# A change to a kernel

A Trainium2 kernel in Tile. Each change is traced through the code before it is run; then its result is given, and at the end why.

## The inputs

From the reference program:

~~~python
D_MODEL = 1024
BATCH = 1
SEQ = 512
DEPTH = 1
HEAD_DIM = 64
D_ATTN = D_MODEL // 2
D_RWKV = D_MODEL - D_ATTN
D_MIX = D_ATTN + D_RWKV
N_ATTN_HEADS = D_ATTN // HEAD_DIM
N_RWKV_HEADS = D_RWKV // HEAD_DIM
DILATED_BRANCHES = ((128, 1), (512, 4), (2048, 16))
Q_BLOCK = 128
LORA_DECAY = 32
LORA_AAA = 32
LORA_MV = 32
LORA_GATE = 96
D_FF = 4 * D_MODEL
NORM_EPS = 1e-6
GN_EPS = 64e-5
N_SHIFT = 3 * D_RWKV + LORA_DECAY + LORA_AAA + LORA_GATE
N_COLS_FIRST = 3 * D_ATTN + N_SHIFT
N_COLS_REST = N_COLS_FIRST + LORA_MV
N_ATTN_HEADS_2 = 8
ATTN_WIDTH = N_ATTN_HEADS_2 * HEAD_DIM
POOL_WIDTH = D_MODEL - ATTN_WIDTH
POOL_WINDOWS = (2, 4, 8, 16)
N_POOL_GROUPS = len(POOL_WINDOWS)
POOL_GROUP = POOL_WIDTH // N_POOL_GROUPS
IN_WIDTH = 3 * ATTN_WIDTH + POOL_WIDTH
MOBA_BLOCK = 256
MOBA_TOPK = 3
QUERY_CHUNK = 32
D_FF_2 = 4 * D_MODEL
EPS = 1e-6
_drawn_inputs = setup_inputs
def setup_inputs(seed=0):
    out = dict(first_inputs(seed))
    for name, value in second_inputs(seed + 1).items():
        if name != "x":
            out[name + "_2"] = value
    return out
def setup_inputs(seed=0):
    import zlib
    import numpy as np
    out = dict(_drawn_inputs(seed))
    spreads = {}
    factors = {'decay_up': 4.921,
     'aaa_a0': 3.62,
     'gn_w': 3.133,
     'gn_b': 8.0,
     'norm_mix_2': 7.107,
     'pool_scale_2': 21.851,
     'norm_mlp_2': 19.055,
     'norm_final_2': 7.401}
    for name, (base, spread) in spreads.items():
        noise = np.random.default_rng([zlib.crc32(name.encode()), seed]).standard_normal(out[name].shape)
        drawn = base * np.exp(spread * noise) if base else spread * noise
        out[name] = __import__('jax').numpy.asarray(drawn.astype(out[name].dtype))
    for name, factor in factors.items():
        out[name] = (out[name] * factor).astype(out[name].dtype)
    return out
~~~

## The kernel

This version passes the check below. Parts that the changes do not touch are left out, as marked.

~~~python
import math
from contextlib import ExitStack
import concourse.bass as bass
import concourse.tile as tile
from concourse import mybir
from concourse._compat import with_exitstack
from concourse.masks import make_identity
F32 = mybir.dt.float32
F32R = mybir.dt.float32r
BF = mybir.dt.bfloat16
I32 = mybir.dt.int32
AF = mybir.ActivationFunctionType
OP = mybir.AluOpType
AX = mybir.AxisListType
S, D, DA, DFF = 512, 1024, 512, 4096
NT = S // 128
KD = D // 128
H, HD = 8, 64
C = 64
NCH = S // C
DECAY = math.exp(-0.5)
BIG = 1.0e30
@with_exitstack
def kernel_body(
    ctx, tc, x, norm_mix_pre, norm_mix_post, norm_ffn_pre, norm_ffn_post, w_in_first, mu_shift,
    attn_out_gain, decay_w0, decay_up, aaa_a0, aaa_up, gate_up, k_k, k_a, r_k, gn_w, gn_b, w_out,
    w_ffn_up, w_ffn_down, norm_mix_2, w_in_2, w_pool_2, pool_scale_2, w_out_2, norm_mlp_2, w_up_2,
    w_down_2, norm_final_2, out, dbg=None,
):
    nc = tc.nc
    const = ctx.enter_context(tc.tile_pool(name="const", bufs=1))
    sb = ctx.enter_context(tc.tile_pool(name="sb", bufs=1))
    ps = ctx.enter_context(tc.tile_pool(name="ps", bufs=8, space=bass.MemoryType.PSUM))
    ctx.enter_context(tc.manual_schedule())
    def b8(shape, dt, name):
        return sb.tile(shape, dt, tag="b8", bufs=16, name=name)
    def t2(shape, name, dt=F32):
        return sb.tile(shape, dt, tag="t2", bufs=16, name=name)
    def t4(shape, name):
        return sb.tile(shape, F32, tag="t4", bufs=2, name=name)
    def small(w, name):
        return sb.tile([128, w], F32, tag="small", bufs=10, name=name)
    def tiny(name):
        return sb.tile([128, 2], F32, tag="tiny", bufs=16, name=name)
    def pt(shape, name):
        return ps.tile(shape, F32, tag="p", name=name)
    def dump(name, ap):
        if dbg is not None and name in dbg:
            nc.sync.dma_start(dbg[name], ap)
    clock = {"PE": 0.0, "V": 0.0, "A": 0.0, "G": 0.0, "D": 0.0}
    there = {}
    def at(x, eng=None):
        if isinstance(x, (tuple, list)):
            return max((at(y, eng) for y in x), default=0.0)
        if not isinstance(x, bass.AP):
            return 0.0
        t, by = there.get(x.tensor.name, (0.0, eng))
        return t + (0.06 if by == eng else 0.2)
    def ran(eng, dst, reads, cost, after=0.0):
        t = max(clock[eng], at(reads, eng), clock["PE"] - 1.0 if eng != "PE" else 0.0)
        clock[eng] = t + cost
        for d in dst:
            there[d.tensor.name] = t + cost + after, eng
    def lead(eng, t):
        return max(0.0, clock[eng] - t - clock["PE"])
    class Engine:
        RATE = {"V": (0.07, 960), "A": (0.09, 1200), "G": (0.06, 460)}
        def __init__(self, eng, real):
            self.eng, self.real = eng, real
        def __getattr__(self, name):
            f = getattr(self.real, name)
            def call(*args, **kw):
                aps = [x for x in list(args) + list(kw.values()) if isinstance(x, bass.AP)]
                dst = [kw.get("out", aps[0])] + ([kw["accum_out"]] if "accum_out" in kw else [])
                n = math.prod(aps[0].shape[1:])
                fixed, rate = self.RATE[self.eng]
                if name in ("memset", "tensor_copy", "tensor_scalar", "iota"):
                    rate *= 2
                ran(self.eng, dst, aps[1:], fixed + n / rate)
                return f(*args, **kw)
            return call
    V, A, G = Engine("V", nc.vector), Engine("A", nc.scalar), Engine("G", nc.gpsimd)
    def dma(dst, src):
        ran("D", [dst], [src], math.prod(dst.shape) / 9e4, 2.0)
        nc.sync.dma_start(dst, src)
    queue, side = [], []
    owed = [0.0]
    def bg(*gens):
        queue.append([[g, 0.0] for g in gens])
    def fork(gen):
        if not queue:
            queue.append([])
        queue[0].append([gen, 0.0])
    def step(task, group):
        try:
            x = next(task[0])
            task[1] = 0.0 if x is None else clock["PE"] + x if isinstance(x, (int, float)) else at(x)
        except StopIteration:
            group.remove(task)
    def pull(n=1, other=0.0):
        while queue and not queue[0]:
            queue.pop(0)
        some = False
        if queue:
            for task in list(queue[0]):
                if n > 0 and task[1] <= clock["PE"]:
                    step(task, queue[0])
                    some = True
                    n -= 1
        owed[0] += other
        while owed[0] >= 1.0:
            owed[0] -= 1.0
            some = beside() or some
        return some
    def beside():
        if side and side[0][1] <= clock["PE"]:
            step(side[0], side)
            return True
        return False
    def alone(other=1.0):
        if not pull(2, other):
            t = [task[1] for task in (queue[0] if queue else []) + side[:1]]
            clock["PE"] = max(clock["PE"] + 0.05, min(t, default=0.0))
    def drain():
        while queue:
            alone(0.0)
    def mm(o, a, b, **kw):
        m, n = math.prod(a.shape[1:]), math.prod(b.shape[1:])
        cost = max(n, 128) / 2400 if a.dtype == F32R else max(0.022, (4 if a.shape[0] > 64 else 2) * n / 2400)
        ran("PE", [o], [a, b], cost)
        nc.tensor.matmul(o, a, b, **kw)
    def tr(o, a):
        ran("PE", [o], [a], 0.107)
        nc.tensor.transpose(o, a, ident)
    RAW, WB = 3, 2
# ... lines 136 to 138 left out
    def w_load():
        j = done["load"]
        if j < len(plan):
            src, shape = plan[j]
            r = sb.tile(shape, F32, tag="raw", bufs=RAW, name="raw")
            dma(r, src)
            raws[j] = r
            done["load"] += 1
    def w_split():
        j = done["split"]
        if j < len(plan):
            shape = plan[j][1]
            h = sb.tile(shape, F32R, tag="wh", bufs=WB, name="wh")
            l = sb.tile(shape, F32R, tag="wl", bufs=WB, name="wl")
            r = raws.pop(j)
            A.copy(h, r)
            splitter[done["split"] % len(splitter)].tensor_tensor(l, r, h.bitcast(F32), op=OP.subtract)
            parts[j] = (h, l)
            done["split"] += 1
            w_load()
    def w_next():
        i = done["use"]
        while done["split"] < min(len(plan), i + WB):
            w_split()
        done["use"] += 1
        return parts.pop(i)
    def p_cols(w, c0, n=128):
        plan.append((w[:, c0:c0 + n].rearrange("(k p) c -> p k c", p=128), [128, 8, n]))
    def p_rows(w, r0, nr, c0, n):
        plan.append((w[r0:r0 + nr, c0:c0 + n].rearrange("(k p) c -> p k c", p=128), [128, nr // 128, n]))
    ATT_RW, RW_ATT = (0, 1, 2, 3, 4, 5, 6, 7), (4, 5, 6, 7, 0, 1, 2, 3)
    NA = 4
    w1, w2 = w_in_first, w_in_2[0]
    rw_cols = [3072, 3104] + [1536 + i * 512 + ft * 128 for ft in range(4) for i in (1, 0)]
    rw_cols += [2560 + ft * 128 for ft in range(4)]
    for c0 in rw_cols[:NA] + rw_cols:
        p_cols(w1, c0)
    def plan_qkv(w):
        for g in range(4):
            p_rows(w, g * 256, 256, 1024, 512)
        for ft in range(4):
            p_cols(w, ft * 128)
            p_cols(w, 512 + ft * 128)
    plan_qkv(w1)
    def plan_out(w, *orders):
        for ks in orders:
            for k in ks:
                p_rows(w, k * 128, 128, 0, 1024)
    def plan_ffn(wu, wd):
        for half in range(2):
            if half == 0:
                for r in range(2):
                    for m in range(NA):
                        p_cols(wu, m * 128)
            for m in range(NA if half == 0 else 0, 16):
                p_cols(wu, half * 2048 + m * 128)
            for c in range(2):
                for r in range(2 if half and c else 1):
                    for g in range(8):
                        p_rows(wd, half * 2048 + g * 256, 256, c * 512, 512)
# ... lines 199 to 209 left out
    plan_ffn(w_up_2[0], w_down_2[0])
    def mm3(o, lh, ll, rh, rl, first, last, rate=1, other=0.0):
        mm(o, lh, rh, start=first, stop=False)
        pull(rate, other)
        mm(o, lh, rl, start=False, stop=False)
        pull(rate, other)
        mm(o, ll, rh, start=False, stop=last)
        pull(rate, other)
    class Mixed:
        def __init__(self):
            self.p, self.ready = {}, set()
        def alloc(self, q, r):
            self.p[q, r] = b8([128, 2, 4, 256], F32R, "mix")
        def sl(self, q, t, part):
            return self.p[q, t // 2][:, part, :, (t % 2) * 128:(t % 2) * 128 + 128]
        def hi(self, k, a, b):
            return self.sl(k // 4, a // 128, 0)[:, k % 4]
        def lo(self, k, a, b):
            return self.sl(k // 4, a // 128, 1)[:, k % 4]
    class Pair:
        def __init__(self, n, name):
            self.h, self.l = [], []
            for _ in range(n // 4):
                self.h.append(b8([128, 4, 512], F32R, name + "h"))
                self.l.append(b8([128, 4, 512], F32R, name + "l"))
        def sl(self, q, t, part):
            return (self.l if part else self.h)[q][:, :, t * 128:(t + 1) * 128]
        def hi(self, k, a=0, b=512):
            return self.h[k // 4][:, k % 4, a:b]
        def lo(self, k, a=0, b=512):
            return self.l[k // 4][:, k % 4, a:b]
    def rstd_of(ss, w, n, eps):
        v = small(w, "var")
        V.tensor_scalar(v, ss, 1.0 / n, eps, op0=OP.mult, op1=OP.add)
        r = small(w, "rstd")
        G.tensor_tensor(r, v, mhalf[:, :w], op=OP.pow)
        return r
    def transpose_to(src, pair, q, t):
        p = pt([128, 4, 128], "tp")
        for k in range(4):
            tr(p[:, k, :], src[k] if isinstance(src, list) else src[:, k * 128:(k + 1) * 128])
        yield p
        ho, lo = pair.sl(q, t, 0), pair.sl(q, t, 1)
        A.copy(ho, p)
        V.tensor_tensor(lo, p, ho.bitcast(F32), op=OP.subtract)
        yield
    def norm_T(src, gain, pair, t):
        h = t4([128, D], "hn")
        j = t2([128, D], "junk", BF)
        ss = small(1, "ss")
        A.activation(j, src, AF.Square, accum_out=ss)
# ... lines 261 to 267 left out
        for q in range(2):
            yield from transpose_to(h[:, q * 512:(q + 1) * 512], pair, q, t)
    def bcast(src, dst):
        dma(dst, src.partition_broadcast(128))
        return dst
    def two_gains(a, b):
        g = b8([128, 2, D], F32, "gains")
        bcast(a, g[:, 0])
        bcast(b, g[:, 1])
        return [[g[:, i, c * 512:c * 512 + 512] for c in range(2)] for i in range(2)]
    def gain_of(a):
        g = [t2([128, 512], "gain") for _ in range(2)]
        for c in range(2):
            bcast(a[c * 512:c * 512 + 512], g[c])
        return g
    hp = Pair(8, "h")
    xres = [b8([128, 2, 1024], F32, "xres") for _ in range(2)]
    xx = [xres[t // 2][:, t % 2] for t in range(NT)]
    def load_x(t):
        dma(xx[t], x[0, t * 128:(t + 1) * 128, :])
    grow = t4([1, D], "grow")
    dma(grow, norm_mix_pre[0:1])
    load_x(0)
    load_x(1)
# ... lines 292 to 296 left out
    for r, src in ((PW0, decay_w0), (PA0, aaa_a0), (PKK, k_k), (PKA, k_a), (PPS, pool_scale_2)):
        dma(prow[r:r + 4], src[0].rearrange("(a b) -> a b", b=128))
    dma(prow[PRK:PRK + 4], r_k[0].rearrange("(a c) b -> a (c b)", c=2))
    dma(prow[PMU:PMU + 12], mu_shift[0, 0:1536].rearrange("(a b) -> a b", b=128))
    dma(prow[PML:PML + 1], mu_shift[0:1, 1536:1664])
    dma(prow[PML + 1:PML + 2], mu_shift[0:1, 1568:1696])
    mhalf = const.tile([128, 8], F32, name="mhalf")
    G.memset(mhalf, -0.5)
    ones = t2([1, 128], "ones")
    G.memset(ones, 1.0)
    g1 = b8([128, D], F32, "g1")
    for c in range(2):
        p = pt([128, 512], "gain")
        mm(p, ones, grow[:, c * 512:c * 512 + 512], start=True, stop=True)
        V.tensor_copy(g1[:, c * 512:c * 512 + 512], p)
    ident = const.tile([128, 128], F32, name="ident")
    make_identity(nc, ident)
    prm = const.tile([128, NPR], F32, name="prm")
    omu = const.tile([128, 14], F32, name="omu")
    masko = const.tile([128, 128], F32, name="masko")
    ind2 = const.tile([128, 2], F32, name="ind2")
    m1 = const.tile([128, 512], F32, name="m1")
    def col(i):
        return prm[:, i:i + 1]
    def delta_to(d):
        G.iota(d, pattern=[[-1, 512]], base=384, channel_multiplier=1, allow_small_or_imprecise_dtypes=True)
    def constants():
        p = pt([128, 128], "pp")
        nc.tensor.transpose(p[:, :NPR], prow, ident[:NPR, :NPR])
        V.tensor_copy(prm, p[:, :NPR])
        V.tensor_scalar(omu, prm[:, PMU:PMU + 14], -1.0, 1.0, op0=OP.mult, op1=OP.add)
        yield
        G.memset(masko, 1.0)
        for hf in range(2):
            rows = masko[hf * 64:hf * 64 + 64]
            G.affine_select(out=rows[:, 0:64], in_=rows[:, 0:64], pattern=[[1, 64]],
                            compare_op=OP.is_gt, fill=0.0, base=0, channel_multiplier=-1)
            G.affine_select(out=rows[:, 64:128], in_=rows[:, 64:128], pattern=[[1, 64]],
                            compare_op=OP.is_ge, fill=0.0, base=0, channel_multiplier=-1)
        G.memset(ind2, 0.0)
        for par in range(2):
            G.memset(ind2[par * 64:par * 64 + 64, par:par + 1], 1.0)
        yield
        work = b8([128, 4, 512], F32, "count")
        delta, di, cnt, tmp = (work[:, i] for i in range(4))
        di, dm = di.bitcast(I32), tmp.bitcast(I32)
        delta_to(delta)
        V.tensor_copy(di, delta)
        yield work
        V.tensor_scalar(cnt, delta, 128.0, None, op0=OP.is_le)
        yield work
        for d in (4, 16):
            V.tensor_single_scalar(dm, di, d - 1, op=OP.bitwise_and)
            yield work
            V.tensor_copy(tmp, dm)
            yield work
            V.scalar_tensor_tensor(cnt, tmp, 0.0, cnt, op0=OP.is_equal, op1=OP.add)
            yield work
        V.tensor_scalar(m1, cnt, 0.0, BIG, op0=OP.is_equal, op1=OP.mult)
        yield work
        for n in (2, 3):
            V.tensor_scalar(tmp, cnt, float(n), -math.log(n), op0=OP.is_equal, op1=OP.mult)
            yield work
            V.tensor_add(m1, m1, tmp)
            yield work
        V.tensor_scalar(tmp, delta, 0.0, BIG, op0=OP.is_lt, op1=OP.mult)
        yield work
        V.tensor_add(m1, m1, tmp)
        yield work
    def proj_feat(pair, a=0, b=512, rate=1, other=0.0, p=None):
        wh, wl = w_next()
        p = pt([128, 512], "pj") if p is None else p
        for k in range(KD):
            mm3(p[:, a:b], wh[:, k], wl[:, k], pair.hi(k, a, b), pair.lo(k, a, b), k == 0, k == KD - 1,
                rate, other / 3)
        return p
    def proj_tok(pair, rate=1):
        pv = [pt([128, 512], "pv") for _ in range(NT)]
        for g in range(4):
            wh, wl = w_next()
            for kk in range(2):
                k = 2 * g + kk
                for t in range(NT):
                    a, b_ = t * 128, (t + 1) * 128
                    mm3(pv[t], pair.hi(k, a, b_), pair.lo(k, a, b_), wh[:, kk], wl[:, kk], k == 0, k == KD - 1,
                        rate)
        dst = b8([128, 4, 512], F32, "vt")
        for t in range(NT):
            (V.tensor_copy if t % 2 else A.copy)(dst[:, t, :], pv[t])
        return dst
    def proj_halves(pair, n, rate=1):
        ps_ = [pt([128, 512], "pj") for _ in range(n)]
        splitter[:] = [V]
        for a, b in ((0, 256), (256, 512)):
            for p in ps_:
                proj_feat(pair, a, b, rate, p=p)
            if a == 0:
                drain()
        splitter[:] = [V]
        return ps_
    def proj_qk(pair, ft, rate=1, other=0.0):
        q, k = t2([128, 512], "q"), t2([128, 512], "k")
        A.activation(q, proj_feat(pair, rate=rate, other=other), AF.Copy, scale=-0.125)
        A.copy(k, proj_feat(pair, rate=rate, other=other))
        qk[ft] = q, k
    qk = {}
    scanm = t2([128, 512], "scanm")
    G.memset(scanm, 1.0)
    G.memset(scanm.rearrange("p (c t) -> p c t", t=C)[:, :, 0:1], 0.0)
    sxg = const.tile([128, 512], F32, name="sxg")
    bk = [b8([128, 2, 1024], F32, "bk") for _ in range(2)]
    xr = [b8([128, 2, 8, 2, 64], F32, "xr") for _ in range(2)]
    bkt = [b8([128, 4, 4, 128], F32, "bkt") for _ in range(2)]
    pcs = const.tile([128, 4, 8], F32, name="pcs")
    bss = const.tile([128, 4, 8], F32, name="bss")
    nn = const.tile([128, 8, 4], F32, name="nn")
    def ch(ap):
        return ap.rearrange("p (c t) -> p c t", t=C)
    def shift(p, i, name):
        s = t2([128, 512], "sh")
        G.memset(s[:, 0:1], 0.0)
        A.activation(s[:, 1:512], p[:, 0:511], AF.Identity, scale=col(PMU + i))
        V.scalar_tensor_tensor(s, p, omu[:, i:i + 1], s, op0=OP.mult, op1=OP.add)
        return s
    g01 = [norm_T(xx[t], [g1[:, 0:512], g1[:, 512:1024]], hp, t) for t in range(NT)]
    for _ in range(2):
        for g in g01[:2]:
            next(g)
    splitter[:] = [G]
    w_split()
    def second_weight():
        yield hp.h[1]
        w_split()
    bg(g01[0], g01[1], second_weight())
    drain()
    splitter[:] = [V]
    bg(g01[2], g01[3])
    first = proj_halves(hp, NA)
    ups = t4([128, 2, 512], "ups")
    for g in range(4):
        dma(ups[32 * g:32 * g + 32, 0], decay_up[0])
        dma(ups[32 * g:32 * g + 32, 1], aaa_up[0])
    consts = constants()
    next(consts)
    next(consts)
    upq = sb.tile([128, 2, 512], F32R, tag="t4", bufs=2, name="upq")
    tw = shift(first.pop(0), 12, "tw")
    A.activation(tw[0:32], tw[0:32], AF.Tanh)
    ag = shift(first.pop(0), 13, "ag")
    A.activation(sxg, ag, AF.Sigmoid)
    def stacked(z):
        q = t2([128, 512], "zq", F32R)
        for r0 in (0, 64):
            A.copy(q[r0:r0 + 32], z[0:32])
            V.tensor_tensor(q[r0 + 32:r0 + 64], z[0:32], q[0:32].bitcast(F32), op=OP.subtract)
        return q
    tw, ag = stacked(tw), stacked(ag)
    A.copy(upq, ups)
    V.tensor_tensor(upq[64:128], ups[64:128], upq[64:128].bitcast(F32), op=OP.subtract)
    def lora():
        for ft in range(4):
            b = bk[ft // 2][:, ft % 2]
            yield tw, ag, upq
            p = pt([128, 512], "lw")
            mm(p, upq[:, 0, ft * 128:(ft + 1) * 128], tw, start=True, stop=True)
            yield p
            sg = t2([128, 512], "sg")
            A.activation(sg, p, AF.Sigmoid, bias=col(PW0 + ft))
            p = pt([128, 512], "la")
            mm(p, upq[:, 1, ft * 128:(ft + 1) * 128], ag, start=True, stop=True)
            yield p, sg
            V.tensor_tensor_scan(b[:, 512:1024], scanm, sg, 0.0, op0=OP.mult, op1=OP.add)
            A.activation(b[:, 0:512], p, AF.Sigmoid, bias=col(PA0 + ft))
            yield
    def turn(ft, v):
        yield v
        p = pt([128, 4, 128], "vt")
        for t in range(NT):
            tr(p[:, t, :], v[:, t * 128:(t + 1) * 128])
        yield p
        for q in range(2):
            for e in range(2):
                r0 = 64 * e
                A.copy(uv[q][r0:r0 + 64, e::2, :, ft, :],
                       p[r0:r0 + 64, 2 * q:2 * q + 2].rearrange("p t (a v) -> p t a v", a=2))
            yield
    def heads(ft, k, r):
        b = bk[ft // 2][:, ft % 2]
        xa = xr[ft // 2][:, ft % 2]
        hd = b8([128, 4, 512], F32, "hd")
        P, Pi, km, aP = (hd[:, i] for i in range(4))
        yield b
        A.activation(P, b[:, 512:1024], AF.Exp, scale=-DECAY)
        V.tensor_scalar(km, b[:, 0:512], 1.0, col(PKA + ft), op0=OP.subtract, op1=OP.mult)
        k, r = (z() if callable(z) else z for z in (k, r))
        yield k
        sq = t2([128, 512], "sq")
        A.activation(sq, k, AF.Square, scale=col(PKK + ft))
        V.scalar_tensor_tensor(km, km, 1.0, k, op0=OP.add, op1=OP.mult)
        yield
        A.activation(Pi, b[:, 512:1024], AF.Exp, scale=DECAY)
        yield hd
        G.tensor_copy(pcs[:, ft, :], ch(P)[:, :, C - 1])
        G.tensor_tensor(aP, b[:, 0:512], Pi, op=OP.mult)
        bb = b.rearrange("p (c s t) -> p c s t", s=4, t=C)
        yield hd, sq
        V.tensor_tensor(bb[:, :, 0::3], km.rearrange("p (c s t) -> p c s t", s=2, t=C),
                        Pi.rearrange("p (c s t) -> p c s t", s=2, t=C), op=OP.mult)
        sums_ = pt([128, 4, 4], "bsp")
        for t in range(NT):
            mm(sums_[:, t, 2:4], sq[:, t * 128:(t + 1) * 128], ind2, start=True, stop=True)
        yield hd
        V.scalar_tensor_tensor(b.rearrange("p (c s) -> p c s", s=256)[:, :, 64:192],
                               k.rearrange("p (c s) -> p c s", s=128), col(PKK + ft),
                               aP.rearrange("p (c s) -> p c s", s=128), op0=OP.mult, op1=OP.mult)
        yield b
        bp = t4([128, 8, 128], "bp")
        G.tensor_tensor(bp, b.rearrange("p (c s) -> p c s", s=128),
                        pcs[:, ft, :, None].to_broadcast([128, 8, 128]), op=OP.mult)
        yield
        V.scalar_tensor_tensor(xa[:, :, 0, 1:C], ch(k)[:, :, 1:C], col(PKK + ft), ch(P)[:, :, 0:C - 1],
                               op0=OP.mult, op1=OP.mult)
        V.tensor_scalar(xa[:, :, 0, 0:1], ch(k)[:, :, 0:1], col(PKK + ft), None, op0=OP.mult)
        yield r
        rk = sq
        V.scalar_tensor_tensor(rk, r, col(PRK + ft), km, op0=OP.mult, op1=OP.mult)
        yield
        G.tensor_tensor(xa[:, :, 1, :], ch(r), ch(P), op=OP.mult)
        yield rk
        for t in range(NT):
            mm(sums_[:, t, 0:2], rk[:, t * 128:(t + 1) * 128], ind2, start=True, stop=True)
        yield sums_
        V.tensor_copy(bss[:, :, 2 * ft:2 * ft + 2], sums_[:, :, 0:2])
        V.tensor_copy(nn[:, ft::4, :], sums_[:, :, 2:4].rearrange("p t a -> p a t"))
        for q in range(2):
            yield bp
            p = pt([128, 4, 128], "bt")
            for c in range(4):
                tr(p[:, c, :], bp[:, 4 * q + c, :])
            yield p
            A.copy(bkt[q][:, :, ft, :], p)
    scr_n = nc.dram_tensor("scr_n", (2, 8, 8, 32), F32, kind="Internal").ap()
    scr_g = nc.dram_tensor("scr_g", (64, 64, 64), F32, kind="Internal").ap()
    scr_t = nc.dram_tensor("scr_t", (64, 32, 32), F32, kind="Internal").ap()
    scr_q = nc.dram_tensor("scr_q", (2, 64, 32, 32), F32, kind="Internal").ap()
    bg(lora())
    for ft in range(4):
        if first:
            z = [lambda p=p, i=i: shift(p, i * 4, "kr") for p, i in zip(first, (1, 0))]
            first = []
        else:
            z = [shift(proj_feat(hp), i * 4 + ft, "kr") for i in (1, 0)]
        (fork if ft % 2 else bg)(heads(ft, *z))
        if ft == 0:
            fork(consts)
    uv = [b8([128, 4, 2, 4, 64], F32, "uv") for _ in range(2)]
    for q in range(2):
        for c in range(4):
            r0 = 64 if c % 2 == 0 else 0
            G.memset(uv[q][r0:r0 + 64, c], 0.0)
    def attention(vt, mask, finish, lag=(2, 4)):
        units = [(ft, i, a) for ft in range(4) for i in range(NT) for a in range(2)]
        sc, pT, pvs, den, mxs = {}, {}, {}, {}, {}
        def scores(u):
            ft, i, a = units[u]
            n, r0 = (i + 1) * 128, a * 64
            if a == 0:
                den[ft, i], mxs[ft, i] = tiny("den"), tiny("max")
            p = pt([128, 512], "sc")
            mm(p[:, :n], qk[ft][0][r0:r0 + 64, i * 128:i * 128 + 128], qk[ft][1][r0:r0 + 64, 0:n],
               start=True, stop=True)
            s = t2([128, 512], "s")
            V.tensor_tensor_reduce(s[:, :n], p[:, :n], mask(2 * ft + a)[:, 512 - n:], 1.0, 3.0e38,
                                   op0=OP.add, op1=OP.min, accum_out=mxs[ft, i][:, a:a + 1])
            A.activation(s[:, :n], s[:, :n], AF.Exp, bias=mxs[ft, i][:, a:a + 1], scale=-1.0,
                         accum_out=den[ft, i][:, a:a + 1])
            sc[u] = s
        def trans(u):
            ft, i, a = units[u]
            s = sc.pop(u)
            p = pt([128, 4, 128], "ptp")
            for j in range(i + 1):
                tr(p[:, j, :], s[:, j * 128:(j + 1) * 128])
            pT[u] = t2([128, 4, 128], "pT")
            (A.copy if a else V.tensor_copy)(pT[u][:, :i + 1], p[:, :i + 1])
        def values(u):
            ft, i, a = units[u]
            if a == 0:
                pvs[0] = pt([128, 2, 64], "pv")
            t, h = pT.pop(u), 2 * ft + a
            for j in range(i + 1):
                mm(pvs[0][:, a, :], t[:, j, :], vt[:, j, h * 64:h * 64 + 64], start=(j == 0), stop=(j == i))
            if a == 1:
                rden = tiny("rden")
                V.reciprocal(rden, den.pop((ft, i)))
                o = qk[ft][0][:, i * 128:(i + 1) * 128].rearrange("p (a v) -> p a v", a=2)
                V.tensor_tensor(o, pvs.pop(0), rden[:, :, None].to_broadcast([128, 2, 64]), op=OP.mult)
                return finish(i) if ft == 3 else None
        fin, wait = [], []
        def finishing():
            if fin and at(wait) <= clock["PE"]:
                wait[:] = [next(fin[0], 0)]
                if wait[0] == 0:
                    fin.pop(0)
        for u in range(len(units) + lag[1]):
            if u < len(units):
                while units[u][0] not in qk:
                    yield 0.2
                yield qk[units[u][0]]
# ... lines 606 to 610 left out
            if lag[1] <= u:
                yield pT[u - lag[1]]
                f = values(u - lag[1])
                if f is not None:
                    fin.append(f)
        while fin:
            yield wait[:]
            finishing()
    mx = Mixed()
    def fin1(i):
# ... lines 621 to 626 left out
        s1 = small(1, "s1")
        V.tensor_reduce(s1, ss, axis=AX.X, op=OP.add)
        r = rstd_of(s1, 1, 512, 1e-6)
        yield r
        for k in range(4):
            V.scalar_tensor_tensor(o[:, k], qk[k][0][:, sl], r, vecs["ag"][:, k * 128:(k + 1) * 128],
                                   op0=OP.mult, op1=OP.mult)
        of = o.rearrange("p f v -> p (f v)")
        dump("at%d" % i, of)
        yield o
        yield from turned(i, [o[:, k] for k in range(4)])
    def fin2(i):
        yield from turned(i, [qk[k][0][:, i * 128:(i + 1) * 128] for k in range(4)])
    def turned(i, src):
        if i % 2 == 0:
            mx.alloc(0, i // 2)
        yield src
        yield from transpose_to(src, mx, 0, i)
        mx.ready.add((0, i))
    om = []
    def unit(ft, par, c):
        return om[c // 2][:, (c % 2) * 8 + par * 4 + ft, :]
    def chunk_products():
        p = pt([32, 128], "n2")
        tr(p, nn.rearrange("p h t -> p (h t)"))
        n2 = t2([32, 128], "n2s")
        V.tensor_scalar(n2, p, 1e-24, None, op0=OP.max)
        for b_ in range(2):
            dma(scr_n[b_].rearrange("h (t c) s -> (h t) c s", c=2),
                n2.rearrange("p (c b s) -> p c b s", c=2, b=2)[:, :, b_])
        for c in range(NCH):
            if c % 2 == 0:
                om.append(b8([128, 16, 128], F32, "om"))
            for par in range(2):
                r0 = par * 64
                p = pt([128, 4, 128], "o")
                for ft in range(4):
                    mm(p[:, ft, :], bk[ft // 2][r0:r0 + 64, ft % 2, c * 128:(c + 1) * 128],
                       xr[ft // 2][r0:r0 + 64, ft % 2, c].rearrange("p a t -> p (a t)"), start=True, stop=True)
                u0 = (c % 2) * 8 + par * 4
                V.tensor_tensor(om[c // 2][:, u0:u0 + 4, :], p,
                                masko[:, None, :].to_broadcast([128, 4, 128]), op=OP.mult)
                yield
            rb = 64 * (1 - c % 2)
            dma(scr_g[c:64:8].rearrange("u s t -> s u t"),
                om[c // 2][rb:rb + 64, (c % 2) * 8:(c % 2) * 8 + 8, 0:64])
        dump("om", om[0])
    def inverse():
        dd = small(32, "dd")
        dma(dd, scr_n.rearrange("b h c s -> (b h c) s"))
        gin = t4([128, 32, 32], "gin")
        for b_ in range(2):
            r0 = 32 * b_
            dma(gin[64 * b_:64 * b_ + 64], scr_g[:, r0:r0 + 32, r0:r0 + 32])
        ti = t4([128, 32, 32], "ti")
        G.memset(ti, 0.0)
        yield dd, gin
        rd = small(32, "rd")
        V.reciprocal(rd, dd)
        V.tensor_copy(ti.rearrange("p a b -> p (a b)")[:, 0::33], rd)
        V.tensor_tensor(gin, gin, rd[:, None, :].to_broadcast([128, 32, 32]), op=OP.mult)
        yield gin
        for j in range(31):
            ni, ncol = 31 - j, j + 1
            o = t2([128, ni, ncol], "outer")
            V.tensor_tensor(o, gin[:, j, j + 1:, None].to_broadcast([128, ni, ncol]),
                            ti[:, j:j + 1, 0:ncol].to_broadcast([128, ni, ncol]), op=OP.mult)
            V.tensor_tensor(ti[:, j + 1:, 0:ncol], ti[:, j + 1:, 0:ncol], o, op=OP.subtract)
            yield lead("V", 1.0)
        dma(scr_t, ti[0:64])
        V.tensor_scalar(gin, ti.rearrange("p i c -> p c i"), -1.0, None, op0=OP.mult)
        dma(scr_q.rearrange("b u s t -> (b u) s t"), gin)
        yield 0.1
        th = b8([128, 32, 64], F32, "th")
        ths.append(th)
        t11 = t4([128, 32, 32], "t11")
        for e in range(2):
            r0 = 64 * (1 - e)
            dma(t11[r0:r0 + 32], scr_t[e::2].rearrange("u i c -> i u c"))
        for par in range(2):
            G.memset(th[par * 64 + 32:par * 64 + 64, :, 0:32], 0.0)
            for b_ in range(2):
                r0 = par * 64 + b_ * 32
                dma(th[r0:r0 + 32, :, b_ * 32:b_ * 32 + 32],
                                  scr_q[b_, par * 32:par * 32 + 32].rearrange("u s t -> s u t"))
        yield t11, th
        fs = t4([128, 2, 16, 32], "fs")
        for e in range(2):
            r0 = 64 * (1 - e)
            p = pt([128, 16, 32], "f")
            for ft in range(4):
                for cp in range(4):
                    for par in range(2):
                        mm(p[par * 64 + 32:par * 64 + 64, ft * 4 + cp, :],
                           unit(ft, par, 2 * cp + e)[r0:r0 + 32, 32:64],
                           t11[r0:r0 + 32, par * 16 + ft * 4 + cp, :], start=True, stop=True)
                yield
            for par in range(2):
                q0 = par * 64 + 32
                (A.copy if par else V.tensor_copy)(fs[q0:q0 + 32, e], p[q0:q0 + 32])
        yield fs
        for e in range(2):
# ... lines 729 to 736 left out
            for par in range(2):
                q0 = par * 64
                V.tensor_scalar(th[q0:q0 + 32].rearrange("p (i e) t -> p i e t", e=2)[:, :, e, 32:64],
                                p[q0:q0 + 32], -1.0, None, op0=OP.mult)
            yield
        dump("th", th)
    ths = []
    def out_pass(r, ks, rate, ready):
        ts = (2 * r, 2 * r + 1)
        pj = {t: [pt([128, 512], "po") for _ in range(2)] for t in ts}
        for k in ks:
            while not ready(k // 4, ts):
                alone()
            wh, wl = w_next()
            for t in ts:
                a, b_ = t * 128, (t + 1) * 128
                for c in range(2):
                    sl = slice(c * 512, c * 512 + 512)
                    mm3(pj[t][c], mx.hi(k, a, b_), mx.lo(k, a, b_), wh[:, 0, sl], wl[:, 0, sl],
                        k == ks[0], k == ks[-1], rate[0], rate[1] / 3)
        return pj
    bg(chunk_products())
    bg(inverse())
    for ft in range(4):
        fork(turn(ft, shift(proj_feat(hp), 8 + ft, "v")))
    splitter[:] = [G]
    vt = proj_tok(hp)
    splitter[:] = [V]
    vecs = {}
    def load_vec():
        vec = b8([128, 4, 512], F32, "vec")
        for i, (name, src) in enumerate((("ag", attn_out_gain), ("gw", gn_w), ("gb", gn_b))):
            vecs[name] = bcast(src[0], vec[:, i])
        vecs["gu"] = vec[:, 3]
        G.memset(vec[0:32, 3], 0.0)
        dma(vec[32:128, 3], gate_up[0])
    bvq = {}
    def bonus(t):
        while t > 1 and (1, t - 2) not in mx.ready:
            yield 0.3
        b = t4([128, 2, 512], "bvq")
        bv = b[:, 0].rearrange("p (f a v) -> p f a v", f=4, a=2)
        for ee in range(2):
            r0 = 64 * ee
            c = 2 * t + ee
            G.tensor_tensor(
                bv[r0:r0 + 64].rearrange("p f a v -> p a f v"), uv[c // 4][r0:r0 + 64, c % 4],
                bss[r0:r0 + 64, t].rearrange("p (f a) -> p a f", a=2)[:, :, :, None].to_broadcast([64, 2, 4, 64]),
                op=OP.mult)
            yield b
        while not vecs:
            yield 0.3
        G.tensor_tensor(b[:, 0], b[:, 0], vecs["gb"], op=OP.add)
        bvq[t] = b[:, 0], b[:, 1]
        yield
    def group_norm(t, yt):
        while t and (1, t - 1) not in mx.ready or chunk_of[0] < 4 or not vecs:
            yield 0.3
        y = yt.rearrange("p f a v -> p (f a) v")
        yf = yt.rearrange("p f a v -> p (f a v)")
        def bc(ap):
            return ap[:, :, None].to_broadcast([128, 8, 64])
        while t not in bvq:
            yield 0.3
        bvf, sq = bvq[t]
        yield yt
        mean = small(8, "mean")
        V.tensor_reduce(mean, y, axis=AX.X, op=OP.add)
        V.tensor_scalar(mean, mean, 1.0 / HD, None, op0=OP.mult)
        yield mean
        V.tensor_tensor(y, y, bc(mean), op=OP.subtract)
        yield yt
        j = sq.rearrange("p (h v) -> p h v", v=64)
        A.activation(j, y, AF.Square)
        yield j
        var = small(8, "var")
        V.tensor_reduce(var, j, axis=AX.X, op=OP.add)
        rs = rstd_of(var, 8, HD, 64e-5)
        yield rs
        V.tensor_tensor(y, y, bc(rs), op=OP.mult)
        yield yt
        V.tensor_tensor(yf, yf, vecs["gw"], op=OP.mult)
        yield yt, bvf
        V.tensor_tensor(yf, yf, bvf, op=OP.add)
        p = pt([128, 512], "gate")
        mm(p, sxg[:, t * 128:(t + 1) * 128], vecs["gu"], start=True, stop=True)
        yield yt, p
        V.tensor_tensor(yf, yf, p, op=OP.mult)
        dump("rw%d" % t, yf)
        yield yt
        if t % 2 == 0:
            mx.alloc(1, t // 2)
        yield from transpose_to(yf, mx, 1, t)
        mx.ready.add((1, t))
    gp = {}
    def rows(par):
        return slice(par * 64, par * 64 + 64)
    def keys_values(c):
        gp[c] = pt([128, 4, 64], "gp")
        for ft in range(4):
            for par in range(2):
                mm(gp[c][rows(par), ft], unit(ft, par, c)[:, 0:64], uv[c // 4][:, c % 4, par, ft, :],
                   start=(ft == 0), stop=(c == 0), skip_group_check=True)
    SR = 1.3
    chunk_of = [-1]
    def chain():
        th, st, yt = ths[0], None, None
        keys_values(0)
        for c in range(NCH):
            q, cc, e = c // 4, c % 4, c % 2
            chunk_of[0] = c
            if e == 0:
                fork(bonus(c // 2))
            bh = 64 * (1 - e)
            g = gp.pop(c)
            if c:
                yield st
# ... lines 854 to 858 left out
            gs = sb.tile([128, 4, 64], F32, tag="gs", bufs=1, name="gs")
            A.copy(gs, g)
            if c and c + 1 < NCH:
                sps = sb.tile([128, 4, 64], F32, tag="sps", bufs=1, name="sps")
# ... lines 863 to 866 left out
            for par in range(2):
                r = rows(par)
                up = pt([128, 4, 64], "up")
                for ft in range(4):
                    mm(up[bh:bh + 64, ft], th[r, ft * 8 + c, :], gs[r, ft], start=True, stop=True)
                (A.copy if par else V.tensor_copy)(uv[q][bh:bh + 64, cc, par], up[bh:bh + 64])
            yp = pt([128, 4, 64], "yp")
            if c:
# ... lines 875 to 880 left out
            if c + 1 < NCH:
# ... lines 882 to 886 left out
                st = sb.tile([128, 4, 64], F32, tag="st", bufs=2, name="st")
                if c:
                    V.tensor_tensor(st, sp, sps, op=OP.add)
                else:
                    V.tensor_copy(st, sp)
            for ft in range(4):
                for par in range(2):
                    mm(yp[rows(par), ft], unit(ft, par, c)[:, 64:128], uv[q][:, cc, par, ft, :],
                       start=(ft == 0 and c == 0), stop=True, skip_group_check=True)
            if e == 0:
                yt = t2([128, 4, 2, 64], "yt")
            for par in range(2):
                A.copy(yt[e * 64:e * 64 + 64, :, par], yp[rows(par)])
            yield
            if e == 1:
                dump("y%d" % (c // 2), yt)
                fork(group_norm(c // 2, yt))
        chunk_of[0] = NCH
    def add_normed(t, src, gain):
        ss = small(2, "ss")
        j = t2([128, D], "junk", BF)
        g = t4([128, D], "gained")
        for c in range(2):
            sl = slice(c * 512, c * 512 + 512)
            A.activation(j[:, sl], src[c], AF.Square, accum_out=ss[:, c:c + 1])
            V.tensor_tensor(g[:, sl], src[c], gain[c], op=OP.mult)
            yield
        yield from add_scaled(t, ss, g)
    def add_scaled(t, ss, g):
        yield ss
        s1 = small(1, "s1")
        V.tensor_tensor(s1, ss[:, 0:1], ss[:, 1:2], op=OP.add)
        r = rstd_of(s1, 1, D, 1e-6)
        yield r, g
        for c in range(2):
            sl = slice(c * 512, c * 512 + 512)
            V.scalar_tensor_tensor(xx[t][:, sl], g[:, sl], r, xx[t][:, sl], op0=OP.mult, op1=OP.add)
            yield
        yield xx[t]
    def in_mx(q, ts):
        return all((q, t) in mx.ready for t in ts)
    bg(chain())
    side.append([attention(vt, lambda h: m1, fin1), 0.0])
    for ft in range(4):
        proj_qk(hp, ft, 1, SR)
# ... lines 932 to 942 left out
    hp = Pair(8, "h")
    def fin_out1(t, pj):
        yield from add_normed(t, pj, gpost)
        dump("x1_%d" % t, xx[t])
        yield from norm_T(xx[t], gains["f"], hp, t)
# ... lines 948 to 950 left out
    bg(*[fin_out1(t, pj[t]) for t in pj])
    def ffn(pair, acc, first, before, early, finish, rate=1):
        def squares(jobs, f):
            for m, p in jobs:
                yield p
                r = t2([128, 512], "relu")
                A.activation(r, p, AF.Relu)
                yield r
                V.tensor_tensor(r, r, r, op=OP.mult)
                A.copy(f.hi(m), r)
                yield f.hi(m)
                V.tensor_tensor(f.lo(m), r, f.hi(m).bitcast(F32), op=OP.subtract)
# ... lines 963 to 973 left out
                def end(t, p, c, half=half):
                    o = acc[t][:, c * 512:c * 512 + 512]
                    if first and half == 0:
                        A.copy(o, p)
                    else:
                        yield p
                        V.tensor_tensor(o, p, o, op=OP.add)
                        yield o
                    if half:
                        yield from (finish if c else early)(t)
# ... lines 984 to 999 left out
    def before1():
        gains["h"] = Pair(8, "h")
    sums = {}
    def early1(t):
        sums[t] = sb.tile([128, 2], F32, tag="sums", bufs=4, name="sums")
        j = t2([128, 512], "junk", BF)
        o = acc[t][:, 0:512]
        A.activation(j, o, AF.Square, accum_out=sums[t][:, 0:1])
        yield j
        V.tensor_tensor(o, o, gains["p"][0], op=OP.mult)
        yield
    def fin_ffn1(t):
        j = t2([128, 512], "junk", BF)
        o = acc[t][:, 512:1024]
        A.activation(j, o, AF.Square, accum_out=sums[t][:, 1:2])
        yield j
        V.tensor_tensor(o, o, gains["p"][1], op=OP.mult)
        yield from add_scaled(t, sums[t], acc[t])
        dump("x2_%d" % t, xx[t])
        yield from norm_T(xx[t], gains["m"], gains["h"], t)
# ... lines 1020 to 1023 left out
    hp = gains["h"]
    qk = {}
    for ft, p in enumerate(proj_halves(hp, NA)):
# ... lines 1027 to 1031 left out
    icnt = const.tile([128, 16], F32, name="icnt")
# ... lines 1033 to 1069 left out
        V.tensor_tensor(m, m, u, op=OP.subtract)
# ... lines 1071 to 1075 left out
        A.activation(y, p, AF.Identity, scale=col(PPS + gi))
# ... lines 1077 to 1087 left out
    for ft in range(4):
        A.activation(keys[ft][0], proj_feat(hp, other=RS2), AF.Copy, scale=-0.125)
        qk[ft] = keys[ft]
    for gi in range(4):
        fork(pool(gi, proj_feat(hp, other=RS2)))
    def in_mx2(q, ts):
        return all((q, t) in mx.ready for t in (range(4) if q else ts))
    gl2, gains["e"] = two_gains(norm_mlp_2[0], norm_final_2)
    hp = Pair(8, "h")
    def fin_out2(t, pj):
        for c in range(2):
            sl = slice(c * 512, c * 512 + 512)
            V.tensor_tensor(xx[t][:, sl], pj[c], xx[t][:, sl], op=OP.add)
            yield xx[t]
        dump("x3_%d" % t, xx[t])
        yield from norm_T(xx[t], gl2, hp, t)
# ... lines 1104 to 1107 left out
    def early2(t):
        sums[t] = sb.tile([128, 2], F32, tag="sums", bufs=4, name="sums")
        j = t2([128, 512], "junk", BF)
        A.activation(j, xx[t][:, 0:512], AF.Square, accum_out=sums[t][:, 0:1])
        yield
# ... lines 1113 to 1128 left out
_INS = ['x', 'norm_mix_pre', 'norm_mix_post', 'norm_ffn_pre', 'norm_ffn_post', 'w_in_first', 'mu_shift',
# ... lines 1130 to 1132 left out
_OUTS = [((1, 512, 1024), 'float32')]
def kernel(**inputs):
# ... lines 1135 to 1141 left out
    for name in _INS:
        a = _np.ascontiguousarray(inputs[name])
        arrays[f"in_{name}_dram"] = a
        args.append(nc.dram_tensor(f"in_{name}_dram", a.shape, _mybir.dt.from_np(a.dtype), kind="ExternalInput").ap())
    for i, (shape, dtype) in enumerate(_OUTS):
        dt = _mybir.dt.from_np(_np.dtype(dtype))
        args.append(nc.dram_tensor(f"out_{i}_dram", shape, dt, kind="ExternalOutput").ap())
# ... lines 1149 to 1154 left out
~~~

## The check

Each version is built for the chip and then run in the instruction-level simulator with its race detector on. The run must end, and the outputs must be finite and agree with the reference within bounds. A version can fail by a data race, a semaphore race, a deadlock, NaN or inf, wrong values, a read of memory that it has not written, or a refusal by the build. The simulator fills memory that was never written with NaN and refuses most reads of bytes that still belong to an earlier tile. Tile gives a tile its slot at its first write; tiles of one tag take their slots in the order in which the code first writes them, while other ready work may be reordered; a deadlock over slots is found when the kernel is built. The race detector takes semaphore waits and drains, with what follows from them, as order. Queue order serves between TensorE's matmuls and transposes, except in the row-tile case below; on another engine it does not order a compute instruction's write after an earlier compute instruction's read, whatever the distance. It also counts as data races, when nothing orders them, two engines on one PSUM bank and 32-partition quadrant, reads included; two matmuls from different row tiles of one tiling mode into one bank and quadrant; and two Pool instructions in which different Q7 cores both read or both write the same 16 partitions, the cores being counted from each operand's start partition. A wait on an engine's compute instruction covers its earlier compute instructions. Most reads of SBUF or PSUM bytes last written under another tensor's name are refused, padding included.

## Change 1, to the kernel above

~~~diff
--- before.py
+++ after.py
@@ -384,7 +384,7 @@
         for t in range(NT):
             (V.tensor_copy if t % 2 else A.copy)(dst[:, t, :], pv[t])
         return dst
-    def proj_halves(pair, n, rate=1):
+    def proj_halves(pair, n, rate=1, then=None):
         ps_ = [pt([128, 512], "pj") for _ in range(n)]
         splitter[:] = [V]
         for a, b in ((0, 256), (256, 512)):
@@ -392,6 +392,8 @@
                 proj_feat(pair, a, b, rate, p=p)
             if a == 0:
                 drain()
+                if then is not None:
+                    bg(then())
         splitter[:] = [V]
         return ps_
     def proj_qk(pair, ft, rate=1, other=0.0):
@@ -431,29 +433,36 @@
     drain()
     splitter[:] = [V]
     bg(g01[2], g01[3])
-    first = proj_halves(hp, NA)
-    ups = t4([128, 2, 512], "ups")
+    def lora_up():
+        yield upr
+        A.copy(upq, upr)
+        yield upq
+        V.tensor_tensor(upq[64:128], upr[64:128], upq[64:128].bitcast(F32), op=OP.subtract)
+        yield
+    upr, upq = b8([128, 2, 512], F32, "upr"), b8([128, 2, 512], F32R, "upq")
     for g in range(4):
-        dma(ups[32 * g:32 * g + 32, 0], decay_up[0])
-        dma(ups[32 * g:32 * g + 32, 1], aaa_up[0])
+        dma(upr[32 * g:32 * g + 32, 0], decay_up[0])
+        dma(upr[32 * g:32 * g + 32, 1], aaa_up[0])
+    first = proj_halves(hp, NA, then=lora_up)
     consts = constants()
     next(consts)
     next(consts)
-    upq = sb.tile([128, 2, 512], F32R, tag="t4", bufs=2, name="upq")
-    tw = shift(first.pop(0), 12, "tw")
-    A.activation(tw[0:32], tw[0:32], AF.Tanh)
-    ag = shift(first.pop(0), 13, "ag")
-    A.activation(sxg, ag, AF.Sigmoid)
-    def stacked(z):
+    def stacked(p, i, act):
+        z = shift(p, 12 + i, "zs")
+        if act is not None:
+            yield z
+            A.activation(z[0:32], z[0:32], act)
+        yield z
         q = t2([128, 512], "zq", F32R)
         for r0 in (0, 64):
             A.copy(q[r0:r0 + 32], z[0:32])
+        yield q
+        for r0 in (0, 64):
             V.tensor_tensor(q[r0 + 32:r0 + 64], z[0:32], q[0:32].bitcast(F32), op=OP.subtract)
-        return q
-    tw, ag = stacked(tw), stacked(ag)
-    A.copy(upq, ups)
-    V.tensor_tensor(upq[64:128], ups[64:128], upq[64:128].bitcast(F32), op=OP.subtract)
-    def lora():
+        return q, z
+    def lora(pw, pa):
+        tw, _ = yield from stacked(pw, 0, AF.Tanh)
+        ag, z = yield from stacked(pa, 1, None)
         for ft in range(4):
             b = bk[ft // 2][:, ft % 2]
             yield tw, ag, upq
@@ -468,6 +477,7 @@
             V.tensor_tensor_scan(b[:, 512:1024], scanm, sg, 0.0, op0=OP.mult, op1=OP.add)
             A.activation(b[:, 0:512], p, AF.Sigmoid, bias=col(PA0 + ft))
             yield
+        A.activation(sxg, z, AF.Sigmoid)
     def turn(ft, v):
         yield v
         p = pt([128, 4, 128], "vt")
@@ -539,7 +549,7 @@
     scr_g = nc.dram_tensor("scr_g", (64, 64, 64), F32, kind="Internal").ap()
     scr_t = nc.dram_tensor("scr_t", (64, 32, 32), F32, kind="Internal").ap()
     scr_q = nc.dram_tensor("scr_q", (2, 64, 32, 32), F32, kind="Internal").ap()
-    bg(lora())
+    bg(lora(first.pop(0), first.pop(0)))
     for ft in range(4):
         if first:
             z = [lambda p=p, i=i: shift(p, i * 4, "kr") for p, i in zip(first, (1, 0))]
~~~

### Trace

1. The diff, hunk by hunk.
 - `proj_halves` gains `then`; after the mid-way `drain()` it queues `bg(then())`.
 - `ups` (tag t4) becomes `upr` (tag b8), loaded by the same eight DMAs, now before `proj_halves`. `upq` moves from t4 to b8, and its copy and subtract move into the generator `lora_up`.
 - `stacked` becomes a generator with `shift` and Tanh inside. `lora(pw, pa)` runs it twice before its `ft` loop.
 - The Sigmoid into `sxg` moves to the end of `lora`.
 - `bg(lora(first.pop(0), first.pop(0)))` passes the PSUM tiles unshifted.

2. Are shapes and contents the same? `upr` is [128,2,512] F32, 4 KiB per partition in an 8 KiB b8 slot, and four groups of 32 rows fill all 128 partitions. `q` gets rows 0-31 and 64-95 from `A.copy`, then 32-63 and 96-127 from V. Each subtract reads `z[0:32]` and `q[0:32]`, both in quadrant 0, and `upq[64:128]` is paired with `upr[64:128]`. Tanh goes to `pw` and none to `pa`, as before. The arithmetic is unchanged.

3. Slots. When `upr` is written, b8 holds hp 4, xres 2 and g1 1, so `upr` is the eighth. Later hp 4, bk 2, xr 2, bkt 2, upq and count make 12, leaving four for `hd`. In PSUM `first` holds 4; pj, lw and la make 7 of 8. t4 loses two users. No overflow shows here.

4. Is `upq` ready before `lora`? `lora_up` is in a group queued before `lora`, and `pull` leaves a group only when it is empty (`while queue and not queue[0]`). Inside `lora`, `yield tw, ag, upq` precedes the matmul. This closes.

5. `sxg` is read in `group_norm`, forked from `chain`, whose group is queued far behind `lora`'s. That order holds.

6. Who writes `bk` before `heads` reads it? Only `lora` writes `b[:, 0:512]` and `b[:, 512:1024]`. `heads(0)` is in a later group. But `heads(1)` comes by `fork`, which appends to `queue[0]`, whatever group is current. Its guard is `yield b`, and `at` looks up `there.get(x.tensor.name, (0.0, eng))`: a tensor not yet written gives 0.2, which is ready at once. So the guard does not wait for a first write. It is also per tensor, not per half. Safety depends on `lora` having got past ft=1 when `heads(1)` runs.

7. How far is `lora` by then? Take PE clock 0 at `bg(lora(...))`. The queue is [lora, consts], [heads0]. For ft=0 nothing is projected. For ft=1 there are two `proj_feat`, 48 matmuls of 512/2400 = 0.213, about 10.2 in all, with one `pull(1)` after each. V `tensor_tensor` and `scalar_tensor_tensor` ops of 512 cost 0.60, A ops 0.52. Each split costs A 0.94 and V 1.14.
 - The split for the first weight holds V to about 1.3. The first `lora` step shifts `pw`; V ends near 1.9, and `yield z` waits to 2.1.
 - Tanh ends near 2.6; the two copies run to about 3.7, and `yield q` waits to 3.9.
 - At PE about 4.05 come two V subtracts to 5.1, then the shift of `pa` with V to 5.7, waiting to 5.9.
 - `consts` takes V meanwhile. At 5.1 the main line shifts the first projection and splits another weight: A to about 6.8, V to about 8.1.
 - Copies for `ag` run to about 7.8; at about 8.1 the subtracts start behind a `consts` op on V and end near 9.9. `yield tw, ag, upq` is ready at about 10.1.
 - So the ft=0 matmul into `lw` comes at about the 48th pull, 10.24. `bk[0]` has not been written.

8. Is that estimate fragile? Without the V contention of `consts` and the splits, the two `stacked` chains still need about 4.5 plus 3.7, and each `ft` adds well over 1 for matmul, Sigmoid, second matmul, scan and waits. The ft=1 write would then be near 11 at best. The printed contention moves it to 14 or later.

9. The next events. The main line shifts `r` and calls `fork(heads(1, *z))`, giving [lora, consts, heads1]. ft=2 starts `proj_feat`:
 - Pull near 10.7: `lora` issues `sg` and the `la` matmul. A has just done the shift and a split copy, so `sg` ends near 12.4 and `lora` waits to about 12.6.
 - Pull near 11.1: `consts` takes a step; V's clock is beyond 13, so it waits to about 14.
 - Pull near 11.3: `heads1`, whose time is 0.0, steps to `yield b`. `bk[0]` is absent from `there`, so it is ready.
 - Pull near 11.5: `heads1` issues `A.activation(P, b[:, 512:1024], AF.Exp, ...)` and `V.tensor_scalar(km, b[:, 0:512], ...)` on `bk[0][:, 1]`.
 The scan and Sigmoid that write `bk[0][:, 1]` are emitted only in the ft=1 trip of `lora`, later in code. Dependencies follow the traced order, so the read gets no edge to a later writer.

10. Did the old order avoid this? There `tw`, `ag` and `upq` were formed in the main line before `bg(lora())`. A has about 5 of work and V somewhat less, so `lora` could start its trips sooner than now, and ft=1 was written before `heads(1)` read it. That margin was the only protection, and the diff spends it on five extra waiting steps.

11. Effect of the read: either the tile has no slot or written bytes yet, or the bytes belong to an earlier tile. Both are a read of memory not written under that name. `heads(1)` would use NaN if it went on, but the read itself comes first.

12. Remaining places: t2 gains one long-lived `z`, small. PSUM tiles `pw` and `pa` are read by A and V after PE work in other banks; two live tiles never share a bank. The left-out parts of `norm_T`, `chain` and `attention` do not decide this.

13. Weighing: the one fault found is the early read of `bk[0]` by `heads(1)`, fixed when the code is traced, not by run-time timing. The uncertainty lies in the engine clocks at the start, which would have to be more than 2 off. The forecast is a read of unwritten memory.

Verdict before the run: it reads memory that it has not written, or goes out of bounds (chance of passing: 14 in 100).

### Result

The version read memory that it had not written, or went out of bounds.

~~~text
RuntimeError: Attempt to read data for sbuf tensor bk_117 (id: 27) accessed memory that's uninitialized
~~~

## Trying a fix

Steps 6 to 9 found this: `bk_117` is one of the two `bk` tiles, and a forked `heads` passes `yield b` before `lora` has written its half. The message names no index. A per-`ft` completion mark must gate every `heads`.

~~~diff
--- before.py
+++ after.py
@@ -461,4 +461,5 @@
             V.tensor_tensor(q[r0 + 32:r0 + 64], z[0:32], q[0:32].bitcast(F32), op=OP.subtract)
         return q, z
+    laid = set()
     def lora(pw, pa):
         tw, _ = yield from stacked(pw, 0, AF.Tanh)
@@ -477,4 +478,5 @@
             V.tensor_tensor_scan(b[:, 512:1024], scanm, sg, 0.0, op0=OP.mult, op1=OP.add)
             A.activation(b[:, 0:512], p, AF.Sigmoid, bias=col(PA0 + ft))
+            laid.add(ft)
             yield
         A.activation(sxg, z, AF.Sigmoid)
@@ -496,4 +498,6 @@
         hd = b8([128, 4, 512], F32, "hd")
         P, Pi, km, aP = (hd[:, i] for i in range(4))
+        while ft not in laid:
+            yield 0.3
         yield b
         A.activation(P, b[:, 512:1024], AF.Exp, scale=-DECAY)
~~~

Each `heads` now reads its half only after both writers are in the traced order. `lora` never waits for `heads` and sits in the same group or an earlier one, so the polling ends. The risk is lateness: `heads(1)` keeps its `hd`, t2 and PSUM tiles longer, and b8 counts close to 16 when `uv` is written. The left-out lines could hide a slot deadlock, but passing looks likelier. Chance of passing: 73 in 100.

The patched version passed the check.

The run confirms that holding `heads(ft)` until `laid` has its `ft` removes the fault; the patched version was not run on a chip. The patch cures it and gives up only the early start. "must gate every `heads`" is too wide: `heads(0)` and `heads(2)` come by `bg`, behind `lora`'s group. "keeps its `hd`" is false of the wait: `hd` gets its slot at its first write, after the gate. It is false of PSUM tiles too: in `heads(1)` and `heads(3)` the shifts that read the projections are traced before the fork, and `sums_` is first written after the gate. Only the shifted t2 tiles `k` and `r` are held through the wait.

## Why change 1 failed

The deciding rule is Tile's, not a fact of the chip: it tracks dependencies in traced order, so a read gets no edge to a later write. A chip would run the same misordered program and compute from stale bytes (not run). In the passing kernel the stacking ran before `bg(lora())`, and only that head start protected the fork.

The trace in hindsight. The forecast was right, by the right cause. Steps 6, 9 and 10 decided it. One step has a false number: step 6 says a tensor not yet written "gives 0.2". With `eng` None the default is `(0.0, eng)`, so `by == eng` and the value is 0.06; it is ready at once either way. The result settles step 11's either-or: the bytes were uninitialized, not another tile's. The clock times in steps 7 to 9 are estimates that the message does not confirm, and it does not show which `heads` call read first: `heads(1)` is likely, `heads(3)` possible. The pass of the patched version fits either.

To carry over. When work moves from the main line into a generator that later tasks may be forked beside, check that each consumer forked beside it waits on a fact set after the producer's write. A modelled ready time that counts an unwritten tensor as ready, or covers a whole tensor for one half, is no such wait.
